# A change to a kernel

A Trainium2 kernel in raw Bass. Each change is traced through the code before it is run; then its result is given, and at the end why.

## The inputs

From the reference program:

~~~python
D_MODEL = 1024
BATCH = 1
SEQ = 256
DEPTH = 2
GRID_W = 64
CTX_LEN = 256
EPS = 1e-6
F32 = jnp.float32
MLA_HEADS = 4
MLA_Q_RANK = 256
MLA_KV_RANK = 128
MLA_NOPE = 64
MLA_ROPE = 32
MLA_V = 64
MLA_QK = MLA_NOPE + MLA_ROPE
Q_BLOCK = 128
ROPE_BASE = 10000.0
HG_HEADS = 4
HG_DK = 64
HG_DV = 64
ML_HEADS = 4
ML_DK = 64
ML_DV = 64
RT_HEADS = 4
RT_DK = 64
RT_DV = 64
CHUNK = 64
N_BRANCH = 4
BRANCH_W = 256
D_FF = 4 * D_MODEL
IN_SIZES = (
    MLA_Q_RANK, MLA_KV_RANK, MLA_ROPE,
    HG_HEADS * HG_DK, HG_HEADS * HG_DV, HG_HEADS * HG_DK, HG_HEADS * HG_DK, HG_HEADS * HG_DV,
    ML_HEADS * ML_DK, ML_HEADS * ML_DK, ML_HEADS * ML_DV, ML_HEADS * ML_DV, 4 * ML_HEADS,
    RT_HEADS * RT_DK, RT_HEADS * RT_DK, RT_HEADS * RT_DV, RT_HEADS * RT_DV,
    N_BRANCH * D_MODEL,
)
IN_WIDTH = sum(IN_SIZES)
kernel_name = 'hybrid_mla_hgrn2_mlstm_retention_dit'
~~~

The reference program's inputs, by name, type and shape:

~~~text
x: float32 [1, 256, 1024]
c: float32 [1, 1024]
ctx: float32 [1, 256, 1024]
c_ctx: float32 [1024]
w_mod: float32 [2, 1024, 6144]
b_mod: float32 [2, 6144]
norm1_g: float32 [2, 1024]
norm2_g: float32 [2, 1024]
w_in: float32 [2, 1024, 7856]
mla_qa_g: float32 [2, 256]
mla_kva_g: float32 [2, 128]
w_uq: float32 [2, 256, 384]
w_ukv: float32 [2, 128, 512]
mla_qn_g: float32 [2, 96]
mla_kn_g: float32 [2, 96]
hg_lb_raw: float32 [2, 256]
hg_norm_g: float32 [2, 64]
ml_gate_b: float32 [2, 16]
ml_norm_g: float32 [2, 64]
rt_decay_logit: float32 [2, 2, 4]
rt_norm_g: float32 [2, 64]
w_branch: float32 [2, 4, 256, 1024]
w_out: float32 [2, 1024, 1024]
w_ff1: float32 [2, 1024, 4096]
w_ff2: float32 [2, 4096, 1024]
~~~

## The kernel

This version passes the check below. Parts that the changes do not touch are left out, as marked.

~~~python
from contextlib import ExitStack
import concourse.bass as bass
from concourse import mybir
ALU = mybir.AluOpType
ACT = mybir.ActivationFunctionType
F32 = mybir.dt.float32
F32R = mybir.dt.float32r
BF16 = mybir.dt.bfloat16
U16 = mybir.dt.uint16
AX_X = mybir.AxisListType.X
P = 128
D = 1024
# ... lines 13 to 16 left out
PADDED = {"H": 128, "X": 128}
T = 512
DEPTH = 2
# ... lines 20 to 25 left out
MERGES = [(l, n, m) for l in range(DEPTH) for n in (2 - 1, 2, 3, 0) for m in range(KD)]
SLOTS = 3
# ... lines 28 to 35 left out
MLA, HG, ML, RT = range(4)
# ... lines 37 to 49 left out
    def at(self, event):
        return self.sem, self.reached.get(event, 1)
def in_turns(columns):
    return columns.rearrange("p (two t) -> p t two", two=2)
def from_turns(columns):
    return columns.rearrange("p (t two) -> p two t", two=2)
def by_halves(columns):
    return columns.rearrange("p (two t) -> p two t", two=2)
def extra(l, stage, i):
# ... lines 59 to 62 left out
    if stage == "in":
        return [("mod", 0, 12 + IN_EXTRA.index(i))] if i in IN_EXTRA else []
# ... lines 65 to 78 left out
           [([2], [3]), ([4, 5], [6, 7])]]
AHEAD = [3, 1]
PARTED = [("in", n) for n in ("hff", "hfb", "hv", "hg", "mq", "mk", "mv", "mo", "rq", "rk", "rv", "rg")]
# ... lines 82 to 90 stand in the diff
    kind, j = part[0], part[-1]
    if kind == "in":
        return j, l, 3 if j in VALUES else 1
    return ("wo", l, 2 * j + 1) if kind == "out" else ("gt", l, part[1], 2 * j + 1)
def before_part(l, part):
    n = PARTED.index(part) - 2
    if n >= 0:
        return part_product(l, PARTED[n])
    return part_product(l - 1, PARTED[n]) if l else None
def next_part(part):
    return PARTED[PARTED.index(part) + 1]
# ... lines 102 to 109 left out
def weight_plan():
    plan = []
    for l in range(DEPTH):
        for n in ("hff", "hfb", "hq", "hv", "hg", "mq", "mk", "mv", "mo", "rq", "rk", "rv", "rg"):
            plan += [("in", l, n)] + extra(l, "in", n)
        plan += gate_blocks(l, HG)
        plan += [("in", l, "kv"), ("in", l, "ql")] + gate_blocks(l, ML, [0]) + [("up", l)]
        plan += gate_blocks(l, ML, [1, 2, 3])
        for n in (RT, MLA):
# ... lines 119 to 133 left out
for _n, _w in (("ident", 128), ("ones", 128), ("upto", 128), ("from", 128), ("rotm", 128),
# ... lines 135 to 141 left out
def build(nc, io, reached):
    with ExitStack() as ctx:
        def sb(name, cols, dt=F32):
            return ctx.enter_context(nc.sbuf_tensor(name, [P, cols], dt))
# ... lines 146 to 155 left out
        SG = sb("SG", 3 * T)[:, :].rearrange("p (a t) -> p a t", a=3)
# ... lines 157 to 172 left out
        with ExitStack() as shared:
            H, OUT, ACC, arena, X, ring, crow = [shared.enter_context(nc.sbuf_tensor(name, [P, units * T + PADDED.get(name, 0)], F32))
                                  for name, units in (("H", KD), ("OUT", 4), ("ACC", KD), ("arena", 45), ("X", KD),
                                                      ("ring", SLOTS * SLOT // T), ("crow", 4))]
        parts = ctx.enter_context(nc.sbuf_tensor("parts", [P, (3 * KD + 4 + 45 + SLOTS * SLOT // T + 4) * T + sum(PADDED.values())], F32R))
        def place_of(i):
            return i * T + sum(PADDED.get(name, 0) for name, first in BEGINS.items() if i >= first)
        whi.append(parts[:, place_of(88):place_of(88) + 4 * T])
        crow = crow[:, :].rearrange("p (s k) -> p s k", s=2)
        X = X[:, PADDED["X"]:].rearrange("p (k t) -> p k t", k=KD)
        H = H[:, PADDED["H"]:].rearrange("p (k t) -> p k t", k=KD)
        ACC = ACC[:, :].rearrange("p (k t) -> p k t", k=KD)
        OUT = OUT[:, :].rearrange("p (n j t) -> p n j t", n=2, j=2)
        PS = [ctx.enter_context(nc.psum_tensor(f"ps{b}", [P, T], F32)) for b in range(ROTATING + 2)]
        def unit(i, n=1):
            return arena[:, i * T:(i + n) * T]
# ... lines 189 to 193 left out
        def tab(name, rows=P):
            a, b = TF[name]
            return tf[0:rows, a:b]
# ... lines 197 to 209 left out
        def home(b):
            return ACC[:, 2:6].rearrange("p k t -> p (k t)") if b == 15 else unit(HOMES[b], 4)
        def part(i, n):
            return parts[:, place_of(i):place_of(i) + n * T]
# ... lines 214 to 230 left out
        MG_W = part(12, 2)[:, 0:KD * 96].rearrange("p (k c) -> p k c", k=KD)
        XR = unit(0, KD).rearrange("p (k t) -> p k t", k=KD)
        def branch_high(n, j):
# ... lines 234 to 245 stand in the diff
            return from_turns(columns)
        def in_order(l, m, columns):
# ... lines 248 to 253 stand in the diff
            a = place_of(73) + (place[part_key(l, part)] % SLOTS) * SLOT
            return parts[:, a:a + SLOT]
# ... lines 256 to 290 left out
        RADF = RTAB[:, 0:1024]
        RADB = RTAB[:, 1024:2048]
# ... lines 293 to 299 stand in the diff
        AKV = unit(24)
        AV = unit(25, 2).rearrange("p (s f) -> p s f", s=4)
        AQ, AK = [unit(i, 3).rearrange("p (b t) -> p b t", b=3) for i in (28, 31)]
        AROPE = unit(28, 6).rearrange("p (x b t) -> p x b t", x=2, b=3)[:, :, 2, 0:LAT]
        ASQ = [[unit(i) for i in units] for units in ((36, 37, 38), (39, 34, 35))]
# ... lines 305 to 338 left out
        s_og = signal("branch_gated")
# ... lines 340 to 403 left out
        def weights(pe, key, cols=None):
# ... lines 405 to 423 left out
        def _(pe):
            turn = [0]
            holder = {}
            def bank(name, fixed=None):
                b = ROTATING + fixed if fixed is not None else turn[0] % ROTATING
                turn[0] += fixed is None
                before = holder.get(b)
                if before is not None and frees:
                    sig, event = frees[before]
                    pe.wait_ge(*signals[sig].at(event))
# ... lines 434 to 444 stand in the diff
                kind, c = part[0], 256
                if kind == "in":
# ... lines 447 to 449 left out
            def parted(key, l, part, j, x_hi, x_lo, n, first=None, m=P, fixed=None):
# ... lines 451 to 453 left out
                for k in range(KD):
# ... lines 455 to 458 left out
                    hi, lo = [in_turns(x[:, k, 0:n]) for x in (x_hi, x_lo)]
# ... lines 460 to 463 left out
            def value_step(l, name, j, k, ps):
# ... lines 465 to 468 left out
                hi, lo = in_turns(w_hi[:, k, :]), in_turns(w_lo[:, k, :])
# ... lines 470 to 485 left out
            def gate_products(l):
# ... lines 487 to 489 left out
                for k in range(KD):
                    for x in (M_HI[l], M_LO[l]):
                        last = pe.matmul(ps[0:96, :], MG_W[:, k, :], in_turns(x[:, k, :]), start=(k == 0 and x is M_HI[l]),
                                         stop=(k == KD - 1 and x is M_LO[l]))
                last.then_inc(*product.up(("mgp", l)))
            def gate_columns(l):
                pe.wait_ge(*s_pa.at(("mgc", l)))
                ps = bank(("mg", l, 0))
                for i in range(4):
                    for r in (FW, BW):
                        last = pe.matmul(ps[r, i * 16:(i + 1) * 16], SG[64:96, 0, i * P + r.start:i * P + r.stop],
# ... lines 501 to 574 left out
            def last_output_tiles(l):
                w_hi, w_lo = split(l, ("out", 3))
                for s in range(2):
                    a = slice(s * LAT, (s + 1) * LAT)
                    for m in (KD - 2, KD - 1):
# ... lines 580 to 582 left out
                        if s and m == KD - 1:
                            half_sum(l, 1, 0)
                        for k in range(KD):
                            if s == 0 and m == KD - 2 and k % 4 == 0:
                                pe.wait_ge(*s_ml.at(("w", l, ("out", 3), k // 4)))
                            hi, lo = [in_turns(x[:, k, a]) for x in (A_HI, A_LO)]
# ... lines 589 to 593 left out
            def half_sum(l, w, s):
                ps = bank(("ss", l, w, s), fixed=s)
                a = slice(s * LAT, (s + 1) * LAT)
                pe.wait_ge(*s_sum.at(("sum", l, w, KD - 2, s)))
                pe.matmul(ps[:, 0:LAT], tab("ones"), ACC[:, 0, a], start=True, stop=False)
                pe.wait_ge(*s_sq.at(("sq", l, w, KD - 1, s)))
                pe.matmul(ps[:, 0:LAT], tab("ones"), ACC[:, KD - 1, a], start=False, stop=True)\
                    .then_inc(*product.up(("ss", l, w, s)))
            def ff_first_halves(l):
                tiles = [(f, j, bank(ff_product(l, f, j))) for f in range(2) for j in range(2)]
                for s in range(2):
                    a = slice(s * LAT, (s + 1) * LAT)
                    for k in range(KD):
                        pe.wait_ge(*s_h.at(("h", l, 1, k, s)))
                        for f, j, ps in tiles:
# ... lines 609 to 611 left out
                            pe.matmul(ps[:, a], w_hi, in_turns(H_HI[:, k, a]), start=(k == 0), stop=False)
                            pe.matmul(ps[:, a], w_lo, in_turns(H_HI[:, k, a]), start=False, stop=False)
                        pe.wait_ge(*s_hl.at(("hl", l, k, s)))
                        for f, j, ps in tiles:
                            w_hi = ff_parts(l, f)[0].rearrange("p (k c) -> p k c", k=KD)[:, k, j * P:(j + 1) * P]
                            last = pe.matmul(ps[:, a], w_hi, in_turns(H_LO[:, k, a]), start=False, stop=(k == KD - 1))
                            if s and k == KD - 1:
                                last.then_inc(*product.up(ff_product(l, f, j)))
                        if s == 0 and k == 2:
                            half_sum(l, 1, 1)
            def norm_sum(l, w):
                n = T if (w == 0 or l == 0) else LAT
                if l == 0 and w == 0:
                    ps = bank(("ss", l, w, 0), fixed=0)
                    pe.wait_ge(*s_sum.at(("sum", l, w, "all")))
                    pe.matmul(ps[:, 0:n], tab("ones"), ACC[:, 0, 0:n], start=True, stop=True)\
# ... lines 628 to 632 left out
                for s, a, ps in sums:
                    pe.matmul(ps[:, 0:LAT], tab("ones"), ACC[:, 0, a], start=True, stop=False)
                for s, a, ps in sums:
                    pe.wait_ge(*s_sq.at(("sq", l, w, KD - 1, s)))
                    pe.matmul(ps[:, 0:LAT], tab("ones"), ACC[:, KD - 1, a], start=False, stop=True)\
                        .then_inc(*product.up(("ss", l, w, s)))
                busy(("norm", l, w), 5)
# ... lines 640 to 647 stand in the diff
                weights(pe, ("gate", l, n, j))
                parted(("gt", l, n, m), l, ("gate", n, j), i, M_HI[l], M_LO[l], T if l == 0 else LAT,
                       fixed=m % 2 if n in (HG, ML) else None)
            def merge(l, n, ms=range(KD), ahead=()):
                nt = T if l == 0 else LAT
                last_round = 1 if l == 0 else 0
                for m in ms:
                    j, i = divmod(m, 2)
                    slot = weights(pe, ("gate", l, n, j))
# ... lines 657 to 668 stand in the diff
                w_hi, w_lo = branch_high(n, j), branch_low(l, n, j)
                x_hi, x_lo = OUT_HI[n], OUT_LO[n]
                key = ("br", l, n, 2 * j + i)
                ps = bank(key)
                c = slice(i * P, (i + 1) * P)
                if i == 0:
                    pe.wait_ge(*s_ml.at(("branch", l, n, j)))
                for k in range(2):
                    if i + j == 0:
                        pe.wait_ge(*s_ml.at(("out", l, n, k)))
                    hi, lo = [in_turns(x[:, k, 0:nt]) for x in (x_hi, x_lo)]
# ... lines 680 to 683 left out
            def branch_turn(n, l, g):
                pe.wait_ge(*s_ov.at(("on", n, l, g)))
                ps = bank(("ot", n, l, g))
                for j in range(2):
                    for i in range(2):
                        last = pe.transpose(ps[:, (2 * j + i) * P:(2 * j + i + 1) * P],
                                            RS[:, g, (2 * i + j) * P:(2 * i + j + 1) * P], tab("ident"))
# ... lines 691 to 790 left out
            def hgrn_values(l):
# ... lines 792 to 795 left out
                for j in range(2):
# ... lines 797 to 812 left out
                    last.then_inc(*product.up(("o", HG, l, j)))
# ... lines 814 to 828 left out
            def mlstm_rows(l):
                pe.wait_ge(*s_lv.at(("before", l, 1, 3)))
# ... lines 831 to 836 left out
            def mlstm_turn(l):
                for r, src in enumerate((GP, FP)):
                    pe.wait_ge(*s_lv.at(("cols", l, r)))
# ... lines 840 to 916 left out
            def retention_values(l, j):
# ... lines 918 to 928 left out
                last.then_inc(*product.up(("o", RT, l, j)))
# ... lines 930 to 1035 left out
            def ff_multiply(l, f):
                nt = T if l == 0 else LAT
                kind, _, b, *half = ff_block(l, f)
                kt, width = (KD, 256) if kind == "ff1" else (16, P)
                w_hi, w_lo = [w.rearrange("p (k c) -> p k c", k=kt) for w in ff_parts(l, f)]
                x_hi, x_lo = (H_HI, H_LO) if kind == "ff1" else (HID_HI, HID_LO)
                for j in range(width // P):
# ... lines 1043 to 1045 left out
                    for k in range(kt):
                        if j == 0 and k % (kt // 2) == 0:
                            pe.wait_ge(*s_wlo.at((l, f, k // (kt // 2))))
# ... lines 1049 to 1155 left out
        def _(sp):
            def load(n):
                key = plan[n]
                if n >= SLOTS and blocks_last:
                    last = blocks_last[plan[n - SLOTS]]
                    before = plan[n - SLOTS]
# ... lines 1162 to 1196 left out
            for n in range(3, len(plan)):
# ... lines 1198 to 1201 left out
                if plan[n][0] == "gate" and plan[n][2:] == (HG, 1):
                    l = plan[n][1]
                    sp.wait_ge(*product.at(("o", HG, l, 1)))
# ... lines 1205 to 1217 left out
                if plan[n][0] == "gate" and plan[n][2:] == (RT, 2):
                    l = plan[n][1]
                    sp.wait_ge(*s_og.at(("og", RT, l, 1)))
# ... lines 1221 to 1224 left out
                    if l == 0:
                        sp.wait_ge(*product.at(("o", RT, 0, 1)))
                        sp.dma_start(unit(13, 4), io["c_rows"]).then_inc(s_crow_late.sem, 16)
                        load_home(16)
                if plan[n][0] == "up":
                    sp.wait_ge(*s_og.at(("og", HG, plan[n][1], 1)))
# ... lines 1231 to 1236 left out
        def _(act):
            def square(l, w, k):
# ... lines 1239 to 1241 left out
                if l > 0 or w > 0:
                    x = (l if w else l - 1, 0 if w else 1, k)
                    if k == KD - 1:
                        for s in range(n // LAT):
                            a = slice(s * LAT, (s + 1) * LAT)
                            act.wait_ge(*s_x.at(("x", *x) if (s + 1) * LAT == n else ("first", *x)))
                            act.activation(ACC[:, k, a], X[:, k, a], ACT.Square, scale=D ** -0.5)\
# ... lines 1249 to 1251 left out
                act.activation(ACC[:, k, 0:n], X[:, k, 0:n], ACT.Square, scale=D ** -0.5)\
                    .then_inc(*s_sq.up(("sq", l, w, k)))
            def root(l, w, s):
# ... lines 1255 to 1257 left out
                act.activation(RS[:, 0, a], ps[:, 0:LAT], ACT.Ln, bias=tab("eps")).then_inc(*s_sq.up(("ln", l, w, s)))
                act.wait_ge(*s_sq.at(("ln", l, w, s)))
                act.activation(RS[:, 0, a], RS[:, 0, a], ACT.Exp, scale=-0.5).then_inc(*s_sq.up(("rt", l, w, s)))
            def norm_halves(l):
                def half_square(k, s):
                    a = slice(s * LAT, (s + 1) * LAT)
                    act.wait_ge(*s_x.at(("x" if s else "first", l, 0, k)))
                    act.activation(ACC[:, k, a], X[:, k, a], ACT.Square, scale=D ** -0.5).then_inc(*s_sq.up(("sq", l, 1, k, s)))
# ... lines 1266 to 1270 left out
                act.preload_act_table_set("natural_log_exp_and_others")
                for k in range(KD - 2):
# ... lines 1273 to 1282 stand in the diff
                half_high(1, 0)
                half_square(KD - 1, 1)
# ... lines 1285 to 1290 left out
            def norm(l, w):
# ... lines 1292 to 1300 left out
                for k in range(KD) if w or l == 0 else [KD - 1]:
# ... lines 1302 to 1304 left out
                    if w == 1 and k in (4, 6):
                        split_high(l, k // 2 - 2)
# ... lines 1307 to 1309 left out
                for s in range(1 if l == 0 and w == 0 else n // LAT):
# ... lines 1311 to 1314 left out
                    act.activation(r, ps[:, 0:a.stop - a.start], ACT.Ln, bias=tab("eps")).then_inc(*s_sq.up(("ln", l, w, s)))
# ... lines 1316 to 1321 left out
                high, raw = (H_HI, NR) if w else (M_HI[l], ACC)
# ... lines 1323 to 1358 left out
            def part_high(l, part):
                before = before_part(l, part) if part in PARTED else None
                if before:
                    act.wait_ge(*product.at(before))
                if (l, part) == (1, PARTED[1]):
# ... lines 1364 to 1366 left out
                a, b = IN_COLS[part[1]] if part[0] == "in" else (0, 256)
                h = KD * (b - a) // 2
# ... lines 1369 to 1375 stand in the diff
                    act.activation(branch_high(n, j), raw[:, 2048:2560].rearrange("p (k c) -> p k c", k=2), ACT.Copy)\
                        .then_inc(*s_mh.up(("branch", l, n, j)))
# ... lines 1378 to 1384 stand in the diff
                for j in range(2 if l == 0 else 1):
                    for d, (rows, t) in enumerate(((FW, BW), (BW, FW))):
# ... lines 1387 to 1396 left out
            def gate_rows(l):
                ps = read(act, ("mgp", l))
                freed(("mgp", l), "projected_scalar", ("mgc", l))
                act.activation(by_halves(SG[0:96, 0, :]), from_turns(ps[0:96, :]), ACT.Copy).then_inc(*s_pa.up(("mgc", l)))
# ... lines 1401 to 1404 left out
            def merged_high(l, ks):
                nt = T if l == 0 else LAT
                for k in ks:
                    act.wait_ge(*s_ma.at(("acc", l, MLA, k)))
                    act.activation(by_halves(A_HI[:, k, inner(l)]), from_turns(ACC[:, k, 0:nt]), ACT.Copy, scale=0.5).then_inc(*s_mh.up(("a", l, k)))
            def split_high(l, f):
                if f == 2:
                    act.wait_ge(*product.at(("wo", l, 5)))
                elif f > 2:
                    act.wait_ge(*product.at(ff_product(l, f - 4 if f == 4 else f - 2)))
                raw = weights(act, ff_block(l, f))
                for x in range(2):
                    a = slice(1024 * x, 1024 * (x + 1))
                    act.activation(ff_parts(l, f)[0][:, a], raw[:, a], ACT.Copy).then_inc(*s_whi.up((l, f, x)))
# ... lines 1419 to 1430 left out
            def evac(l, name, j):
                nt = T if l == 0 else LAT
                key = (name, l, j)
                if name in ("hff", "hfb"):
                    ps = read(act, key)
                    keys, r = (EARLY, FW) if name == "hff" else (LATE, BW)
                    for i in range(2):
                        src = from_turns(ps[64 * i:64 * i + 64, :])
                        act.activation(by_halves(keys[r, 2 * j + i, :]), src, ACT.Sigmoid, scale=-1.0)
                        last = act.activation(by_halves(FT[r, 2 * j + i, :]), src, ACT.Sigmoid)
# ... lines 1441 to 1484 left out
            def branch_features(n, l):
# ... lines 1486 to 1494 left out
                for j in range(2):
                    ps = read(act, ("os", n, l, j))
                    freed(("os", n, l, j), "branch_raw", ("oln", n, l, j))
                    act.activation(RS[:, j, 0:nt], ps[:, 0:nt], ACT.Ln, bias=tab("eps")).then_inc(*s_oa.up(("oln", n, l, j)))
# ... lines 1499 to 1512 left out
            def gate(l, n, m):
# ... lines 1514 to 1517 left out
                if i >= 3:
                    before = MERGES[i - 3]
                    act.wait_ge(*(s_mv.at(("mp", *before)) if before[1] == HG else s_ma.at(("acc", *before))))
                act.activation(SG[:, i % 3, 0:nt], ps[:, 0:nt], ACT.Tanh, scale=0.5).then_inc(*s_sg.up(("sg", l, n, m)))
# ... lines 1522 to 1550 left out
            def mlstm(l):
# ... lines 1552 to 1557 left out
                for h in range(HEADS):
# ... lines 1559 to 1562 left out
                    merge(l, HG, HG_FILL[h])
# ... lines 1564 to 1576 left out
            def mla_keys(l):
                act.wait_ge(*s_og.at(("og", HG, l, 1)))
                ps = read(act, ("kv", l, 0))
                act.activation(by_halves(AKV), from_turns(ps[:, :]), ACT.Copy).then_inc(*s_aa.up(("kvc", l)))
                freed(("kv", l, 0), "mla_scalar", ("kvsq", l))
                act.activation(by_halves(SQ[:, 0, :]), from_turns(ps[:, :]), ACT.Square).then_inc(*s_aa.up(("kvsq", l)))
            def mla_latents(l):
                nt = T if l == 0 else LAT
                last_round = 1 if l == 0 else 0
                for j in range(2):
                    ps = read(act, ("ql", l, j))
                    act.activation(by_halves(AQL[:, j, 0:nt]), from_turns(ps[:, 0:nt]), ACT.Copy).then_inc(*s_aa.up(("qlc", l, j)))
                    if j:
                        act.wait_ge(*product.at(("ot", ML, l, 0)))
# ... lines 1591 to 1597 stand in the diff
                freed(("kvs", l), "mla_scalar", ("kvrt", l))
                act.activation(aroot[:, 0:4], ps[:, 0:4], ACT.Sqrt, bias=tab("eps"), scale=1.0 / 128)\
                    .then_inc(*s_aa.up(("kvrt", l)))
                ps = read(act, ("qls", l))
                freed(("qls", l), "mla_scalar", ("qlrt", l))
                act.activation(aroot[:, 4:4 + nt // P], ps[:, 0:nt // P], ACT.Sqrt, bias=tab("eps"), scale=1.0 / 256)\
# ... lines 1604 to 1606 left out
            def mla_head_norms(l):
# ... lines 1608 to 1622 left out
                for x in range(2):
# ... lines 1624 to 1627 left out
                    act.activation(r, ps[:, 0:n], ACT.Ln, bias=tab("eps")).then_inc(*s_aa.up(("hln", l, x)))
# ... lines 1629 to 1659 left out
            for l in range(DEPTH):
# ... lines 1661 to 1717 left out
                for t, (before, after) in enumerate(RT_FILL[l]):
# ... lines 1719 to 1726 left out
                    if not after:
                        gate(l, MLA, 1)
# ... lines 1729 to 1734 left out
                out_high(MLA, l)
                if l == 0:
                    gate(l, MLA, 2)
                merge(l, MLA, range(2 if l == 0 else 0, KD), ahead=[2] if l == 0 else [])
                merged_high(l, [KD - 2, KD - 1])
                norm(l, 1)
                split_high(l, 2)
                for f in range(FF_STEPS):
# ... lines 1743 to 1748 left out
                    if 0 < f and f + 2 < FF_STEPS:
                        split_high(l, f + 2)
# ... lines 1751 to 1755 left out
        def _(dve):
            def half_residual(l, m, s):
# ... lines 1758 to 1761 left out
                dve.scalar_tensor_tensor(out=by_halves(X[:, m, a]), in0=from_turns(ps[:, 0:LAT]), scalar=modv[:, l, 16 + m, s:s + 1],
                                         in1=by_halves(XR[:, m, a]), op0=ALU.mult, op1=ALU.add)\
                    .then_inc(*s_x.up(("x" if s else "first", l, 0, m)))
            def half_sum(l, s):
                a = slice(s * LAT, (s + 1) * LAT)
                k = KD - 2
                dve.wait_ge(*s_sq.at(("sq", l, 1, k, s)))
                dve.wait_ge(*s_sum.at(("sum", l, 1, k - 1)))
                dve.tensor_tensor(ACC[:, 0, a], ACC[:, 0, a], ACC[:, k, a], ALU.add).then_inc(*s_sum.up(("sum", l, 1, k, s)))
            def norm_halves(l):
# ... lines 1772 to 1781 left out
                                             in1=H_HI[:, k, a], op0=ALU.add, op1=ALU.subtract)\
                        .then_inc(*s_hl.up(("hl", l, k, s)))
# ... lines 1784 to 1797 stand in the diff
                for k in range(1, KD):
                    half_norm(k, 1)
                    half_low(k - 1, 1)
                half_low(KD - 1, 1)
            def norm(l, w):
# ... lines 1803 to 1806 left out
                if l == 0 and w == 0:
                    for k in range(1, KD, 2):
                        dve.wait_ge(*s_sq.at(("sq", l, w, k)))
                        dve.tensor_tensor(ACC[:, k - 1, :], ACC[:, k - 1, :], ACC[:, k, :], ALU.add)\
                            .then_inc(*s_sum.up(("sum", l, w, k)))
                        if k > 1:
                            dve.wait_ge(*s_sum.at(("sum", l, w, k)))
                            event = ("sum", l, w, "all" if k == KD - 1 else k - 1)
                            dve.tensor_tensor(ACC[:, 0, :], ACC[:, 0, :], ACC[:, k - 1, :], ALU.add).then_inc(*s_sum.up(event))
# ... lines 1816 to 1825 left out
                raw = NR if w else ACC
# ... lines 1827 to 1848 left out
            def input_low(l, w, k):
                n = T if (w == 0 or l == 0) else LAT
                raw, high, low = (NR, H_HI, H_LO) if w else (ACC, M_HI[l], M_LO[l])
# ... lines 1852 to 1861 left out
            def sum_square(l, w, k):
# ... lines 1863 to 1866 left out
                dve.tensor_tensor(ACC[:, 0, 0:n], ACC[:, 0, 0:n], ACC[:, k, 0:n], ALU.add)\
                    .then_inc(*s_sum.up(("sum", l, w, k)))
            def part_low(l, part, halves=range(2)):
# ... lines 1870 to 1873 left out
                h = KD * (b - a) // 2
                for x in halves:
# ... lines 1876 to 1882 stand in the diff
                                      branch_high(n, j), ALU.subtract).then_inc(*s_ml.up(("branch", l, n, j)))
            def out_low(n, l):
                nt = T if l == 0 else LAT
                for j in range(2):
                    dve.wait_ge(*s_mh.at(("out", l, n, j)))
                    dve.tensor_tensor(OUT_LO[n][:, j, 0:nt], OUT[:, n % 2, j, 0:nt], OUT_HI[n][:, j, 0:nt], ALU.subtract)\
                        .then_inc(*s_ml.up(("out", l, n, j)))
# ... lines 1890 to 1896 left out
            def merged_low(l, ks):
                nt = T if l == 0 else LAT
                for k in ks:
                    dve.wait_ge(*s_mh.at(("a", l, k)))
                    dve.scalar_tensor_tensor(out=by_halves(A_LO[:, k, inner(l)]), in0=from_turns(ACC[:, k, 0:nt]), scalar=0.5,
# ... lines 1902 to 1912 stand in the diff
                new_last[ff_block(l, f)] = ff_product(l, f) if f == 2 else (l, f, 1)
            def hidden(l, m):
# ... lines 1915 to 1917 left out
                dve.tensor_tensor(in_order(l, m, HID_LO[:, m % 16, inner(l)]), turned(l, m, SG[:, m % 3, 0:nt]),
                                  in_order(l, m, HID_HI[:, m % 16, inner(l)]), ALU.subtract)\
                    .then_inc(*s_f2.up(("hid", l, m)))
            def first_modulation(i):
# ... lines 1922 to 1925 left out
                dve.tensor_tensor(m, ps[:, 0:8].rearrange("p (j x s) -> p j x s", j=2, x=2),
                                  b.unsqueeze(3).broadcast_to([P, 2, 2, 2]), ALU.add).then_inc(*s_mod.up(("first", i)))
                dve.wait_ge(*s_mod.at(("first", i)))
                k = slice(2 * i, 2 * i + 2)
                dve.scalar_tensor_tensor(out=coefv[:, 0, 0, k], in0=modv[:, 0, 8 + 2 * i:10 + 2 * i, :], scalar=1.0,
                                         in1=prm(0, "g1")[:, k].unsqueeze(2).broadcast_to([P, 2, 2]),
# ... lines 1932 to 2081 left out
                dve.tensor_tensor(F_AT[2 * L], f[:, :, :, 0], f[:, :, :, 1], ALU.mult).then_inc(*s_hd.up(("gate", l, 2 * L)))
# ... lines 2083 to 2097 left out
            def branch_features(n, l):
                nt = T if l == 0 else LAT
                gain = prm(l, {HG: "hgn", RT: "rtn"}[n])
                gate, name = {HG: (HGT, "hg"), RT: (RG, "rg")}[n]
# ... lines 2102 to 2107 left out
                if n == HG:
                    part_low(l, ("gate", n, 0))
                for j in range(2):
                    dve.wait_ge(*s_ov.at(("on", n, l, j)))
                    dve.wait_ge(*s_pa.at((name, l, 1)))
                    dve.tensor_tensor(OUT[:, n % 2, j, 0:nt], RS[:, j, 0:nt], gate[:, j, 0:nt], ALU.mult)\
                        .then_inc(*s_og.up(("og", n, l, j)))
                out_low(n, l)
            def branch_tokens(l):
# ... lines 2117 to 2121 left out
                for g in rounds:
# ... lines 2123 to 2127 left out
                    dve.tensor_tensor(RS[:, g, :].rearrange("p (x f) -> p x f", f=HD),
                                      src.rearrange("p (x f) -> p x f", f=HD),
                                      r.unsqueeze(2).broadcast_to([P, 8, HD]), ALU.mult)\
                        .then_inc(*s_ov.up(("on", ML, l, g)))
                part_low(l, ("gate", ML, 0))
                for g in rounds:
                    a = slice(g * LAT, (g + 1) * LAT)
                    dve.wait_ge(*s_pa.at(("mo", l, 1)))
                    ps = read(dve, ("ot", ML, l, g))
                    freed(("ot", ML, l, g), "branch_gated", ("og", ML, l, g))
                    for j in range(2):
# ... lines 2139 to 2144 stand in the diff
                    if m % 2 == 0 and parts:
                        part_low(l, next_part(("gate", n, m // 2)))
# ... lines 2147 to 2154 stand in the diff
                        merged_low(l, [m - 2])
            def mlstm_gates(l):
                g = gates.rearrange("p s (d x h) -> p s d x h", d=2, x=2)
# ... lines 2158 to 2167 left out
                for d, seq in ((0, (2, 3, 0, 1)), (1, (3, 2, 1, 0))):
                    dve.wait_ge(*s_lv.at(("logf", l)))
                    last = dve.tensor_copy(lbefore[:, seq[1], d, :], logf[:, seq[0], d, :])
                    for i in (1, 2):
                        last.then_inc(*s_lv.up(("before", l, d, i)))
                        dve.wait_ge(*s_lv.at(("before", l, d, i)))
                        last = dve.tensor_tensor(lbefore[:, seq[i + 1], d, :], lbefore[:, seq[i], d, :],
                                                 logf[:, seq[i], d, :], ALU.add)
                    last.then_inc(*s_lv.up(("before", l, d, 3)))
            def mlstm_columns(l):
                g = gates.rearrange("p s (d x h) -> p s d x h", d=2, x=2)
                ps = read(dve, ("lF", l))
                freed(("lF", l), "mlstm_vector", ("cols", l, 0))
# ... lines 2181 to 2183 left out
                dve.tensor_copy(fp, f).then_inc(*s_lv.up(("cols", l, 1)))
                dve.tensor_tensor(gp, g[:, :, :, 0, :], f, ALU.subtract).then_inc(*s_lv.up(("cols", l, 0)))
# ... lines 2186 to 2204 left out
            def mlstm(l):
                nt = T if l == 0 else LAT
                nb = 6 if l == 0 else 4
                for h in range(HEADS):
# ... lines 2209 to 2228 left out
                    merge(l, HG, HG_FILL[h])
                mlstm_out(l, HEADS - 1)
            def mlstm_out(l, h):
                n = 4 if l == 0 else 2
                for d in range(2):
# ... lines 2234 to 2252 left out
                    dve.tensor_tensor(out, o[:, :, 0:HD], t.unsqueeze(2).broadcast_to([P, n, HD]), ALU.mult)\
# ... lines 2254 to 2263 left out
                        .then_inc(*s_rv.up(("lgam", l)))
            def retention_turn(l):
                for x, src in enumerate((RQ, RK)):
# ... lines 2267 to 2273 stand in the diff
                    dve.tensor_tensor(v, v, RCOS.unsqueeze(1).broadcast_to([P, 2, LAT]), ALU.mult)\
                        .then_inc(*s_rv.up(("cos", l, x)))
                    dve.wait_ge(*s_rv.at(("cos", l, x)))
                    dve.tensor_tensor(v, v, tmp, ALU.add).then_inc(*s_rv.up(("rot", l, x)))
                    dve.wait_ge(*s_rv.at(("rot", l, x)))
            def retention_probs(l, j):
                for b in range(3 if l == 0 else 2):
                    for h in (2 * j, 2 * j + 1):
# ... lines 2282 to 2285 left out
                        dve.scalar_tensor_tensor(out=RPTS[h][b], in0=ps[:, :], scalar=HD ** -0.5,
# ... lines 2287 to 2347 left out
                merge(l, ML, [3, 4])
            def mla_turn(l):
# ... lines 2350 to 2356 stand in the diff
                    .then_inc(*s_av.up(("cos", l)))
                dve.wait_ge(*s_av.at(("cos", l)))
                dve.tensor_tensor(AROPE, AROPE, tmp, ALU.add).then_inc(*s_av.up(("rope", l)))
# ... lines 2360 to 2369 left out
            def residual(l, product_key, event):
# ... lines 2371 to 2375 left out
                for s in range(nt // LAT):
# ... lines 2377 to 2379 left out
                    out, before = X[:, m, a], x[:, m, a]
                    value = from_turns(ps[:, 0:nt])
                    if l == 0:
                        value = value[:, s]
                    else:
                        out, before = by_halves(out), by_halves(before)
                    last = dve.scalar_tensor_tensor(out=out, in0=value, scalar=modv[:, l, 16 + 24 * w + m, s:s + 1],
                                                    in1=before, op0=ALU.mult, op1=ALU.add)
# ... lines 2388 to 2396 left out
            for l in range(DEPTH):
# ... lines 2398 to 2457 left out
                branch_features(HG, l)
# ... lines 2459 to 2461 left out
                merge(l, HG, [0, 1])
# ... lines 2463 to 2470 left out
                part_low(l, next_part(("gate", RT, 0)))
                branch_features(RT, l)
                for pair in range(2):
                    mla_max(l, 0, pair)
                merge(l, RT, [0, 1], parts=False)
                for t, (before, after) in enumerate(RT_FILL[l]):
                    merge(l, RT, before)
                    if not before:
                        part_low(l, next_part(("gate", MLA, 0)))
# ... lines 2480 to 2483 left out
                    merge(l, RT, after)
# ... lines 2485 to 2489 left out
                for j in range(2):
                    dve.wait_ge(*product.at(("ao", l, last_tile)))
                    dve.wait_ge(*s_oa.at(("rb", l, j)))
                    freed(("o", MLA, l, j), "branch_gated", ("og", MLA, l, j))
                    dve.tensor_tensor(OUT[:, MLA % 2, j, 0:nt], PS[ROTATING + j][:, 0:nt], RS[:, j, 0:nt], ALU.mult)\
                        .then_inc(*s_og.up(("og", MLA, l, j)))
                out_low(MLA, l)
                for m in range(KD):
                    merge(l, MLA, [m], parts=l > 0 or m > 0)
# ... lines 2499 to 2501 left out
                for m in range(KD if l else KD - 2):
# ... lines 2503 to 2511 left out
                    if m == 4:
                        split_low(l, 0)
# ... lines 2514 to 2520 stand in the diff
                for f in range(FF_STEPS):
                    kind, _, b, *half = ff_block(l, f)
# ... lines 2523 to 2526 left out
                    if 0 < f and f + 2 < FF_STEPS:
                        split_low(l, f + 2)
# ... lines 2529 to 2542 left out
        def _(pool):
            def merge(l, n, ms=range(KD)):
                nt = T if l == 0 else LAT
                for m in ms:
                    pool.wait_ge(*s_mv.at(("mp", l, n, m)))
                    before = MERGES[MERGES.index((l, n, m)) - KD]
                    if before[1] != HG:
                        pool.wait_ge(*s_ma.at(("acc", *before)))
                    pool.tensor_tensor(ACC[:, m, 0:nt], ACC[:, m, 0:nt], SG[:, MERGES.index((l, n, m)) % 3, 0:nt], ALU.add)\
                        .then_inc(*s_ma.up(("acc", l, n, m)))
            def hidden(l, m):
# ... lines 2554 to 2558 left out
                pool.tensor_tensor(SG[:, m % 3, 0:nt], r, r, ALU.mult).then_inc(*s_fp.up(("sq", l, m)))
# ... lines 2560 to 2602 left out
def tables():
# ... lines 2604 to 2617 left out
    def turn(m, start, half):
# ... lines 2619 to 2650 left out
def kernel(x, c, ctx, c_ctx, w_mod, b_mod, norm1_g, norm2_g, w_in, mla_qa_g, mla_kva_g, w_uq, w_ukv,
# ... lines 2652 to 2674 left out
    for l in range(DEPTH):
# ... lines 2676 to 2679 left out
        def cols(v):
# ... lines 2681 to 2735 left out
~~~

## The check

Each version is built for the chip and then run in the instruction-level simulator with its race detector on. The run must end, and the outputs must be finite and agree with the reference within bounds. A version can fail by a data race, a semaphore race, a deadlock, NaN or inf, wrong values, a read of memory that it has not written, or a refusal by the build. The simulator fills memory that was never written with NaN and refuses most reads of bytes that still belong to an earlier tile.

## Change 1, to the kernel above

~~~diff
--- before.py
+++ after.py
@@ -82,9 +82,11 @@
 PARTED += [("gate", HG, j) for j in range(4)] + [("in", "kv"), ("in", "ql")]
 PARTED += [("gate", n, j) for n in (ML, RT, MLA) for j in range(4)] + [("out", b) for b in range(4)]
 VALUES = ("hv", "mv", "rv")
-OUT_HIGH = {HG: 13, RT: 8, MLA: 17}
-BRANCH_HIGH = {HG: (15, 26), RT: (10, 11), MLA: (10, 11)}
+OUT_HIGH = {HG: 13, ML: 19, RT: 8, MLA: 17}
+BRANCH_HIGH = {HG: (15, 26), ML: (21, 44), RT: (10, 11), MLA: (10, 11)}
 FF_STEPS = 4 * KD
+def in_parts(l, n):
+    return n != ML or l == 0
 def part_key(l, part):
     return (part[0], l) + part[1:]
 def part_product(l, part):
@@ -234,12 +236,6 @@
             return part(20 + BRANCH_HIGH[n][j % 2], 1).rearrange("p (k c) -> p k c", k=2)
         def branch_low(l, n, j):
             return low_of(l, ("gate", n, j))[:, 2048:2560].rearrange("p (k c) -> p k c", k=2)
-        def branch_before(n, j):
-            i = PARTED.index(("gate", n, j)) - 2
-            before = PARTED[i]
-            return before[1:] if before[0] == "gate" and before[1] in OUT_HIGH else None
-        OUT_HI = {n: part(20 + i, 2).rearrange("p (j t) -> p j t", j=2) for n, i in OUT_HIGH.items()}
-        OUT_LO = {n: part(8 + 2 * (n % 2), 2).rearrange("p (j t) -> p j t", j=2) for n in OUT_HIGH}
         def turned(l, m, columns):
             if l == 0 and m < 4:
                 return columns.rearrange("p (s t two) -> p s two t", s=2, two=2)
@@ -248,6 +244,12 @@
             if l == 0 and m < 4:
                 return columns.rearrange("p (s two t) -> p s two t", s=2, two=2)
             return by_halves(columns)
+        def branch_before(n, j):
+            i = PARTED.index(("gate", n, j)) - 2
+            before = PARTED[i]
+            return before[1:] if before[0] == "gate" else None
+        OUT_HI = {n: part(20 + i, 2).rearrange("p (j t) -> p j t", j=2) for n, i in OUT_HIGH.items()}
+        OUT_LO = {n: part(8 + 2 * (n % 2), 2).rearrange("p (j t) -> p j t", j=2) for n in OUT_HIGH}
         def high_of(part):
             return HQ_HI if part == ("in", "hq") else whi[PARTED.index(part) % 2]
         def low_of(l, part):
@@ -293,7 +295,7 @@
         RCOS, RSIN = RTAB[:, 2048:2304], RTAB[:, 2304:2560]
         RD = [unit(i, 2) for i in (13, 15, 40, 42)]
         RDB = unit(17, 2)
-        RPTS = [[unit(i) for i in units] for units in ((17, 18, 19), (20, 21, 22), (36, 37, 38), (23, 24, 39))]
+        RPTS = [[unit(i) for i in units] for units in ((8, 9, 12), (17, 18, 22), (36, 37, 38), (23, 24, 39))]
         QL_SQ = [SQ[:, 1, :], RS[:, 0, :]]
         ACOS, ASIN = unit(27)[:, 0:LAT], unit(27)[:, LAT:T]
         AQL = unit(22, 2).rearrange("p (j t) -> p j t", j=2)
@@ -434,11 +436,10 @@
                 holder[b] = name
                 new_banks[name] = b
                 return PS[b]
-            def dense(name, w, cols, rhs, kt, n, m=P, turn=False):
+            def dense(name, w, cols, rhs, kt, n, m=P):
                 ps = bank(name)
                 for k in range(kt):
-                    x = rhs[:, k, 0:n]
-                    last = pe.matmul(ps[0:m, 0:n], w[:, k, cols:cols + m], in_turns(x) if turn else x,
+                    last = pe.matmul(ps[0:m, 0:n], w[:, k, cols:cols + m], rhs[:, k, 0:n],
                                      start=(k == 0), stop=(k == kt - 1))
                 last.then_inc(*product.up(name))
             def split(l, part):
@@ -640,8 +641,7 @@
             def spread(key, columns, nt, m=P):
                 ps = bank(key)
                 for s in range(nt):
-                    last = pe.matmul(ps[0:m, s * P:(s + 1) * P], columns[:, s:s + 1].broadcast_to([P, m]),
-                                     tab("ident"), start=True, stop=True)
+                    last = pe.transpose(ps[0:m, s * P:(s + 1) * P], columns[:, s:s + 1].broadcast_to([P, m]), tab("ident"))
                 last.then_inc(*product.up(key))
             def gate(l, n, m):
                 j, i = divmod(m, 2)
@@ -657,12 +657,12 @@
                     wb = slot[:, 2048:2560].rearrange("p (k c) -> p k c", k=2)
                     if (n, m) not in ahead:
                         gate(l, n, m)
-                    if n in OUT_HIGH:
+                    if in_parts(l, n):
                         branch_parted(l, n, j, i, nt)
                     else:
                         if m == 0:
                             pe.wait_ge(*s_og.at(("og", n, l, last_round)))
-                        dense(("br", l, n, m), wb, i * P, OUT[:, n % 2], 2, nt, turn=True)
+                        dense(("br", l, n, m), wb, i * P, OUT[:, n % 2], 2, nt)
                     if i:
                         new_last[("gate", l, n, j)] = ("br", l, n, m)
             def branch_parted(l, n, j, i, nt):
@@ -1273,10 +1273,11 @@
                     if k in (0, 2, 4):
                         part_high(l, ("out", 1 + k // 2))
                     square(l, 1, k)
-                    if k in (4, 5):
-                        split_high(l, k - 4)
+                    if k == 4:
+                        split_high(l, 0)
                 half_square(KD - 2, 0)
                 half_square(KD - 1, 0)
+                split_high(l, 1)
                 root(l, 1, 0)
                 half_square(KD - 2, 1)
                 half_high(0, 0)
@@ -1369,7 +1370,7 @@
                 for x in range(2):
                     act.activation(hi[:, h * x:h * (x + 1)], raw[:, h * x:h * (x + 1)], ACT.Copy)\
                         .then_inc(*s_mh.up(("w", l, part, x)))
-                if part[0] == "gate" and part[1] in OUT_HIGH:
+                if part[0] == "gate" and in_parts(l, part[1]):
                     n, j = part[1:]
                     if branch_before(n, j):
                         act.wait_ge(*product.at(("br", l, branch_before(n, j)[0], 2 * branch_before(n, j)[1] + 1)))
@@ -1378,7 +1379,7 @@
             def out_high(n, l):
                 nt = T if l == 0 else LAT
                 for j in range(2):
-                    act.wait_ge(*s_og.at(("og", n, l, j)))
+                    act.wait_ge(*s_og.at(("og", n, l, 1 if n == ML else j)))
                     act.activation(OUT_HI[n][:, j, 0:nt], OUT[:, n % 2, j, 0:nt], ACT.Copy).then_inc(*s_mh.up(("out", l, n, j)))
             def hgrn_halves(l):
                 act.wait_ge(*s_hp.at(("pt", l, 32, 1, 1 - l)))
@@ -1591,7 +1592,10 @@
                     freed(("ql", l, j), "mla_scalar", ("qlsq", l, j))
                     act.activation(by_halves(QL_SQ[j][:, 0:nt]), from_turns(ps[:, 0:nt]), ACT.Square).then_inc(*s_aa.up(("qlsq", l, j)))
                 retention_decay(l, 1)
-                act.wait_ge(*s_og.at(("og", ML, l, last_round)))
+                if in_parts(l, ML):
+                    out_high(ML, l)
+                else:
+                    act.wait_ge(*s_og.at(("og", ML, l, last_round)))
                 gate(l, ML, 0)
                 act.preload_act_table(ACT.Sqrt)
                 ps = read(act, ("kvs", l))
@@ -1784,14 +1788,17 @@
                 half_residual(l, KD - 2, 0)
                 half_sum(l, 0)
                 half_residual(l, KD - 1, 0)
+                split_low(l, 1, [0])
                 half_residual(l, KD - 2, 1)
                 half_norm(0, 0)
-                half_sum(l, 1)
                 half_norm(1, 0)
                 half_residual(l, KD - 1, 1)
+                half_sum(l, 1)
                 for k in range(2, KD):
                     half_low(k - 2, 0)
                     half_norm(k, 0)
+                    if k == 3:
+                        split_low(l, 1, [1])
                 half_low(KD - 2, 0)
                 half_low(KD - 1, 0)
                 half_norm(0, 1)
@@ -1876,7 +1883,7 @@
                     c = slice(h * x, h * (x + 1))
                     dve.wait_ge(*s_mh.at(("w", l, part, x)))
                     dve.tensor_tensor(lo[:, c], raw[:, c], hi[:, c], ALU.subtract).then_inc(*s_ml.up(("w", l, part, x)))
-                if part[0] == "gate" and part[1] in OUT_HIGH:
+                if part[0] == "gate" and in_parts(l, part[1]):
                     n, j = part[1:]
                     dve.wait_ge(*s_mh.at(("branch", l, n, j)))
                     dve.tensor_tensor(branch_low(l, n, j), raw[:, 2048:2560].rearrange("p (k c) -> p k c", k=2),
@@ -1902,11 +1909,11 @@
                                              in1=by_halves(A_HI[:, k, inner(l)]),
                                              op0=ALU.mult, op1=ALU.subtract)\
                         .then_inc(*s_ml.up(("a", l, k)))
-            def split_low(l, f):
+            def split_low(l, f, xs=range(2)):
                 i = place[ff_block(l, f)]
                 raw = ring[:, (i % SLOTS) * SLOT:(i % SLOTS + 1) * SLOT]
                 hi, lo = ff_parts(l, f)
-                for x in range(2):
+                for x in xs:
                     a = slice(1024 * x, 1024 * (x + 1))
                     dve.wait_ge(*s_whi.at((l, f, x)))
                     dve.tensor_tensor(lo[:, a], raw[:, a], hi[:, a], ALU.subtract).then_inc(*s_wlo.up((l, f, x)))
@@ -2139,6 +2146,8 @@
                         last = dve.scalar_tensor_tensor(out=OUT[:, ML % 2, j, a], in0=ps[:, j * 256:(j + 1) * 256],
                                                         scalar=prm(l, "mln"), in1=LO[:, j, a], op0=ALU.mult, op1=ALU.mult)
                     last.then_inc(*s_og.up(("og", ML, l, g)))
+                if in_parts(l, ML):
+                    out_low(ML, l)
             def merge(l, n, ms=range(KD), parts=True):
                 nt = T if l == 0 else LAT
                 for m in ms:
@@ -2147,8 +2156,10 @@
                     dve.wait_ge(*s_sg.at(("sg", l, n, m)))
                     ps = read(dve, ("br", l, n, m))
                     freed(("br", l, n, m), "merge_product", ("mp", l, n, m))
-                    g = SG[:, MERGES.index((l, n, m)) % 3, 0:nt]
-                    dve.scalar_tensor_tensor(out=ACC[:, m, 0:nt] if n == HG else g, in0=g, scalar=1.0, in1=ps[:, 0:nt],
+                    g, branch = SG[:, MERGES.index((l, n, m)) % 3, 0:nt], ps[:, 0:nt]
+                    if not in_parts(l, n):
+                        g, branch = from_turns(g), by_halves(branch)
+                    dve.scalar_tensor_tensor(out=ACC[:, m, 0:nt] if n == HG else g, in0=g, scalar=1.0, in1=branch,
                                              op0=ALU.add, op1=ALU.mult)\
                         .then_inc(*s_mv.up(("mp", l, n, m)))
                     if n == MLA and m >= 2:
@@ -2267,7 +2278,7 @@
                     ps = read(dve, ("rr", l, x))
                     freed(("rr", l, x), "retention_vector", ("sin", l, x))
                     dve.wait_ge(s_rtab.sem, 16 * (l + 1))
-                    tmp = unit(20).rearrange("p (j t) -> p j t", j=2)
+                    tmp = unit(34).rearrange("p (j t) -> p j t", j=2)
                     v = src[:, :, 0:LAT]
                     dve.tensor_tensor(tmp, ps[:, :].rearrange("p (j t) -> p j t", j=2),
                                       RSIN.unsqueeze(1).broadcast_to([P, 2, LAT]), ALU.mult).then_inc(*s_rv.up(("sin", l, x)))
@@ -2350,7 +2361,7 @@
                 ps = read(dve, ("ar", l))
                 freed(("ar", l), "mla_vector", ("sin", l))
                 dve.wait_ge(s_atab.sem, 16 * (l + 1))
-                tmp = unit(44).rearrange("p (x t) -> p x t", x=2)
+                tmp = unit(35).rearrange("p (x t) -> p x t", x=2)
                 dve.tensor_tensor(tmp, ps[:, :].rearrange("p (x t) -> p x t", x=2),
                                   ASIN.unsqueeze(1).broadcast_to([P, 2, LAT]), ALU.mult).then_inc(*s_av.up(("sin", l)))
                 dve.tensor_tensor(AROPE, AROPE, ACOS.unsqueeze(1).broadcast_to([P, 2, LAT]), ALU.mult)\
@@ -2514,7 +2525,6 @@
                     if m == KD - 1:
                         split_low(l, 1)
                 if l == 0:
-                    split_low(l, 1)
                     sum_square(l, 1, KD - 3)
                 norm(l, 1)
                 split_low(l, 2)
~~~

### Trace

1. Inventory, in diff order.
- Tables: `OUT_HIGH[ML]=19`, `BRANCH_HIGH[ML]=(21, 44)`, new `in_parts(l, n)`, true except for ML at l=1.
- `branch_before` moves and loses its `OUT_HIGH` test; `OUT_HI`/`OUT_LO` gain ML.
- `RPTS` heads 0 and 1 move to units (8,9,12) and (17,18,22).
- `dense` loses `turn`; `spread` uses `pe.transpose`.
- PE `merge`: ML goes to `branch_parted` at l=0, plain `dense` at l=1.
- ACT `norm_halves`: `split_high(l, 1)` moves later; `part_high` test; `out_high` event; `mla_latents` calls `out_high(ML, l)`.
- DVE `norm_halves`: `split_low(l, 1)` in two halves, `half_sum(l, 1)` later; `part_low` test; `xs` argument; `out_low(ML, l)`; `merge` views; tmp units 20→34 and 44→35; old `split_low(l, 1)` removed.

2. Map of bytes. `place_of` counts H at 0, OUT 8, ACC 12, arena 20, X 65, ring 73. So `part(20 + i)` is arena unit i. `OUT_HI[ML]` covers units 19 and 20; `branch_high(ML, j)` is 21 for even j, 44 for odd. `OUT_LO[ML]` is part 8 and 9, which is `OUT[:, 0]`, written in place by `out_low` over its own in0. This is the scheme that MLA already follows.

3. Do units 19, 20, 21 and 44 still have tenants? The old `RPTS` held 19, 20, 21; the new lists hold none of them. Old tmp of `retention_turn` was 20, now 34. Old tmp of `mla_turn` was 44, now 35. `AQL` is 22 and 23, `RDB` 17 and 18, `RD` 13-16 and 40-43. In the printed lines the four units are clear in this phase. Earlier tenants at lines 256 to 290 and `HOMES` are left out.

4. New places of `RPTS`. Head 0 uses 8, 9, 12. `OUT_HI[RT]` is 8 and 9, but `out_high(RT)` waits for `("og", RT, l, j)`, which follows the normalised output, so after the retention values were formed from the probabilities. `branch_high(RT)` is 10 and 11, disjoint. c_rows in `unit(13, 4)` misses 12. Head 1 takes 17 and 18, which head 0 had, slightly later than before. Unit 22 stays with head 1. No overlap is shown.

5. tmp in 34 and 35. `ASQ[1]` is (39, 34, 35). Unit 35 is its block b=2, the square of the rope block, which comes before ("rope", l); the tmp is last read by that very add. Unit 34 is read by the `rot` add long before the squares. AK ends at 33 and `RPTS[2]` begins at 36, so neither is clipped.

6. `branch_before`. PARTED runs gate HG 0-3, kv, ql, gate ML 0-3, RT 0-3. For (ML,0), two back is kv: None. (ML,1): ql, None. (ML,2): (ML,0), wait on ("br", l, ML, 1), the last reader of unit 21. (ML,3): ("br", l, ML, 3) for 44. (RT,0): (ML,2), wait on ("br", l, ML, 5). At l=1 the key also exists, since `dense(("br", l, n, m), ...)` ends in `product.up(name)`. Can that new wait block ACT for ever? PE issues br 5 right after gate product 5, which `part_high` already awaits; br 5 asks for the ML weights and halves from part 2, split earlier. The same form serves (MLA,0) on RT 2. The exact position of that call on ACT is left out.

7. ML output at l=0. `branch_tokens` increments `("og", ML, l, g)` after both j columns of group g. A half of j needs both groups, so `1 if n == ML else j` is right: `out_high` j=0 waits for g=1. DVE then waits in `out_low` for `("out", 0, ML, j)`. ACT reaches `out_high` after ("ot", ML, 0, 0) and `retention_decay(l, 1)`. PE gives ot independently of DVE's later work; the old code waited for og at that same spot. Only a wait inside `retention_decay` on a DVE event after `branch_tokens` would close a cycle; its body is left out, and decay rows come from `lgam`. PE `branch_parted` waits `s_ml.at(("out", l, n, k))` for k=0 and 1 when i+j=0, and `("branch", l, n, j)` at i=0. Producers and readers match, and `part_low` writes `branch_low` under the same `in_parts` test as `part_high`.

8. Column order. Gate products stream `in_turns`, so ps column 2t+two holds token two*half+t. At l=0 `branch_parted` also streams in turns, and merge uses flat g and flat ps: matched. At l=1 `dense` gives natural order; g becomes `from_turns(g)`, axes [two, t], and branch `by_halves`, axes [two, t]. Both are [P, 2, 128]. The output goes through the same turned view of SG, so the Pool add to ACC sees turned order as with the other branches. n is never HG there, so ACC is not written with a natural view. One PSUM input only, which VectorE allows.

9. PE at l=1 waits `s_og.at(("og", ML, 1, last_round))` with last_round=0, and nt=256. OUT holds the natural values and `out_low` is skipped, so OUT is intact. `wb` at 2048:2560 is not overwritten by `branch_low`, since the test is false. Good.

10. `spread`. The old matmul was columns.T @ ident; a transpose computes in.T @ identity, per the Trainium skill's TensorE page. Input and output are fp32, so each element is whole and the PSUM page's narrow-element pairing does not arise. One 128-column piece per s; a `first_mm` clear of the bank does no harm because nothing accumulates. Values are the same.

11. `norm_halves`, l=0. ACT: squares of 6 and 7 at s=0, then `split_high(0, 1)`, root, and so on. DVE: residual 7 s=0, then `split_low(l, 1, [0])` waits `(0, 1, 0)`. ACT needs only the raw block, previously fetched earlier still, so its load depends on nothing in this passage. Then PE `half_sum(0, 1, 0)` needs sum 6 and sq 7 at s=0: both come before. ACT root feeds `half_norm(0, 0)`.

12. Does the moved `half_sum(l, 1)` starve anyone? It waits for sq(6, s=1), issued by ACT after root. DVE first does `half_norm(1, 0)`, needing root, then residual 7 s=1, which comes from `last_output_tiles`, finished before `ff_first_halves`. PE wants sum(6, s=1) only after k=2 at s=0; its k=0 step wants `half_low(0, 0)`, which follows `half_sum`. `split_low(l, 1, [1])` comes at k=3 after `half_norm(3, 0)`; PE's w_lo for k=4 needs it, while `half_low(2, 0)`, wanted by PE at k=2, comes after it but its wait is on ACT's `split_high` already done. No cycle.

13. Is each half written once? At l=0 the loop runs to m=5, so `m == KD - 1` never fires; the removed call is replaced by [0] and [1]. At l=1, m=7 fires as before. `new_last` gets the same value twice, (l, 1, 1), whose increment comes with the second call.

14. Weighing. The riskiest accesses are the new tenants of units 8, 9, 12, 34, 21 and 44, whose earlier occupants are partly left out; for ML reuse the line `act.wait_ge(*product.at(("br", l, ...)))` closes the cycle of slots. No printed line shows a fault, so the forecast is a pass, with residual risk of a race from a left-out alias.

Verdict before the run: it passes the check (chance of passing: 73 in 100).

### Result

The version passed the check. It also gave the right result on a Trainium2 chip.

## Why change 1 passed

A near version failed with a data race:

~~~text
RaceCondition: Single-core race (core 0)
WRITE(parts) without proper synchronization with prior op READ(parts) which is PE instruction #2114, but this WRITE is only synchronized with PE instructions through #2112.
Prior Instruction I-2531 :  PE Matmult out=[dt.float32@ps2_set:[[512, 128], [1, 512]]] in=[dt.float32r@parts_set+4224:[[47360, 128], [1, 256], [256, 2]], dt.float32r@parts_set+33024:[[47360, 128], [1, 128]]] start_tensor_calc=False stop_tensor_calc=False tile_size=(128, 128) tile_position=(0, 0) 
[cut]
~~~

From that version to this one:

~~~diff
--- before.py
+++ after.py
@@ -237,7 +237,4 @@
         def branch_low(l, n, j):
             return low_of(l, ("gate", n, j))[:, 2048:2560].rearrange("p (k c) -> p k c", k=2)
-        def branch_before(n, j):
-            i = PARTED.index(("gate", n, j)) - 2
-            before = PARTED[i]
         def turned(l, m, columns):
             if l == 0 and m < 4:
@@ -248,4 +245,7 @@
                 return columns.rearrange("p (s two t) -> p s two t", s=2, two=2)
             return by_halves(columns)
+        def branch_before(n, j):
+            i = PARTED.index(("gate", n, j)) - 2
+            before = PARTED[i]
             return before[1:] if before[0] == "gate" else None
         OUT_HI = {n: part(20 + i, 2).rearrange("p (j t) -> p j t", j=2) for n, i in OUT_HIGH.items()}
~~~

`branch_high(ML, j)` has two slots, arena units 21 and 44, so block j overwrites block j-2. The ScalarE copy into the slot is held by `if branch_before(n, j): act.wait_ge(*product.at(("br", l, ...)))`, which for (ML,3) names ("br", l, ML, 3), the last product to read unit 44.

In the near version the `return` of `branch_before` stood after `return by_halves(columns)` in `in_order`, where it is dead. `branch_before` then returned None for every block and the wait vanished.

The message fits. Offset 33024 is 64·512 + 128 + 128: unit 44 past one 128-column pad, then the i=1 columns at k=0. Offset 4224 is 8·512 + 128, which is `OUT_LO[ML]`. So the prior read is a low-times-high matmul of ("br", 0, ML, 3) or ("br", 0, ML, 7), which read the same addresses; the lost wait points to the first. The write is not named; it is likely the copy for (ML,3). It was ordered only through PE #2112, likely the gate product, while the reader is #2114.

The deciding rule is in the code: one slot, a later writer, and a gate-product wait that precedes the branch matmuls. The moved function restores the wait.

The trace in hindsight. The forecast was right. Step 6 decided it: it worked out the slot predecessors, (ML,2) on ("br", l, ML, 1) and (ML,3) on ("br", l, ML, 3), and step 14 named that wait as the closing line.

Step 4 is false in "No overlap is shown": head 1 of `RPTS` holds 17 and 18, which `RDB` and `OUT_HI[MLA]` also hold, and 22, which `AQL` holds. Those must be kept apart in time, and the ordering lines are mostly left out.

Steps 3 and 7 rested on left-out earlier tenants and on the unseen `retention_decay` body. The pass settles for the checker that neither races nor deadlocks; the correct chip run supports the values.

To carry over. When a helper that names the previous user of a two-slot buffer is moved or extended to another branch, check that its `return` is still reachable and that for each block it names the product that reads the slot last, since a helper returning None removes the wait silently.
